# A change to a kernel

A Trainium2 kernel in raw Bass. Each change is traced through the code before it is run; then its result is given, and at the end why.

## The inputs

From the reference program:

~~~python
D_MODEL = 2048
BATCH = 1
SEQ = 256
DEPTH = 2
GRID_W = 64
CTX_LEN = 256
HEAD_DIM = 128
A_Q_HEADS = 8
A_KV_HEADS = 2
B_Q_HEADS = 8
B_KV_HEADS = 2
WINDOW = 128
ATTN_BLOCK = 128
ROPE_THETA = 10000.0
AXIS_DIM = HEAD_DIM // 2
Q_WIDTH = (A_Q_HEADS + B_Q_HEADS) * HEAD_DIM
KV_WIDTH = (A_KV_HEADS + B_KV_HEADS) * HEAD_DIM
ATTN_IN_WIDTH = Q_WIDTH + 2 * KV_WIDTH
HYENA_ORDER = 2
HYENA_IN_WIDTH = (HYENA_ORDER + 1) * D_MODEL
SHORT_CONV = 3
FILTER_EMB = 33
FILTER_HIDDEN = 64
DECAY_TARGET = 1e-2
FAST_DECAY_PCT = 0.3
SLOW_DECAY_PCT = 1.5
MAX_DECAY = math.log(DECAY_TARGET) / FAST_DECAY_PCT
MIN_DECAY = math.log(DECAY_TARGET) / SLOW_DECAY_PCT
D_FF = 4 * D_MODEL
N_MOD = 6
N_ATTN_LAYERS = (DEPTH + 1) // 2
N_HYENA_LAYERS = DEPTH // 2
EPS = 1e-6
kernel_name = 'hybrid_swa_axial_hyena_dit_block'
_drawn_inputs = setup_inputs
def setup_inputs(seed: int = 0) -> dict:
    key = jax.random.key(seed)
    ks = iter(jax.random.split(key, 40))
    def nrm(shape, scale):
        return scale * jax.random.normal(next(ks), shape, jnp.float32)
    D = D_MODEL
    NA = N_ATTN_LAYERS
    NH = N_HYENA_LAYERS
    return {
        'x': nrm((BATCH, SEQ, D), 1.0),
        'c': nrm((BATCH, D), 1.0),
        'ctx': nrm((BATCH, CTX_LEN, D), 1.0),
        'c_ctx': nrm((D,), 1.0),
        'mod_w': nrm((DEPTH, D, N_MOD * D), 0.5 * D ** -0.5),
        'mod_b': nrm((DEPTH, N_MOD * D), 0.01),
        'norm_mix_g': 1.0 + nrm((DEPTH, D), 0.02),
        'norm_mlp_g': 1.0 + nrm((DEPTH, D), 0.02),
        'attn_w_in': nrm((NA, D, ATTN_IN_WIDTH), D ** -0.5),
        'attn_w_out': nrm((NA, Q_WIDTH, D), Q_WIDTH ** -0.5),
        'attn_sink': nrm((NA, A_Q_HEADS), 1.0),
        'attn_q_norm': 1.0 + nrm((NA, HEAD_DIM), 0.02),
        'attn_k_norm': 1.0 + nrm((NA, HEAD_DIM), 0.02),
        'hy_w_in': nrm((NH, D, HYENA_IN_WIDTH), D ** -0.5),
        'hy_b_in': nrm((NH, HYENA_IN_WIDTH), 0.01),
        'hy_conv_w': nrm((NH, SHORT_CONV, HYENA_IN_WIDTH), SHORT_CONV ** -0.5),
        'hy_conv_b': nrm((NH, HYENA_IN_WIDTH), 0.01),
        'hy_f_w1': nrm((NH, FILTER_EMB, FILTER_HIDDEN), FILTER_EMB ** -0.5),
        'hy_f_b1': nrm((NH, FILTER_HIDDEN), 0.1),
        'hy_f_freq1': 1.0 + nrm((NH, FILTER_HIDDEN), 0.02),
        'hy_f_w2': nrm((NH, FILTER_HIDDEN, FILTER_HIDDEN), FILTER_HIDDEN ** -0.5),
        'hy_f_b2': nrm((NH, FILTER_HIDDEN), 0.1),
        'hy_f_freq2': 1.0 + nrm((NH, FILTER_HIDDEN), 0.02),
        'hy_f_w3': nrm((NH, FILTER_HIDDEN, HYENA_ORDER * D), FILTER_HIDDEN ** -0.5),
        'hy_skip': nrm((NH, HYENA_ORDER, D), 0.5),
        'hy_w_out': nrm((NH, D, D), D ** -0.5),
        'hy_b_out': nrm((NH, D), 0.01),
        'mlp_w1': nrm((DEPTH, D, D_FF), D ** -0.5),
        'mlp_w2': nrm((DEPTH, D_FF, D), D_FF ** -0.5),
        'final_g': 1.0 + nrm((D,), 0.02),
    }
def setup_inputs(seed=0):
    import zlib
    import numpy as np
    out = dict(_drawn_inputs(seed))
    spreads = {}
    factors = {'norm_mix_g': 2.884,
     'norm_mlp_g': 4.523,
     'attn_sink': 64.0,
     'attn_q_norm': 8.0,
     'attn_k_norm': 8.0,
     'hy_b_in': 12.164,
     'hy_conv_b': 12.977,
     'hy_f_freq1': 4.704,
     'hy_f_freq2': 5.087,
     'hy_b_out': 200.0,
     'final_g': 24.79}
    for name, (base, spread) in spreads.items():
        noise = np.random.default_rng([zlib.crc32(name.encode()), seed]).standard_normal(out[name].shape)
        drawn = base * np.exp(spread * noise) if base else spread * noise
        out[name] = jnp.asarray(drawn.astype(out[name].dtype))
    for name, factor in factors.items():
        out[name] = (out[name] * factor).astype(out[name].dtype)
    return out
~~~

## The kernel

This version passes the check below. Parts that the changes do not touch are left out, as marked.

~~~python
import math
from contextlib import ExitStack
import numpy as np
import concourse.bass as bass
from concourse import mybir
P = 128
D = 2048
TOK = 256
KB = D // P
D_FF = 4 * D
GRID_W = 64
HEAD = 128
# ... lines 13 to 26 left out
N_MOD = 6
UNIT_KB = 4
# ... lines 29 to 35 stand in the diff
ACT = mybir.ActivationFunctionType
ALU = mybir.AluOpType
AX = mybir.AxisListType
ds = bass.ds
# ... lines 40 to 48 left out
COS, SIN, MASK, N_ROPE = 0, TOK, 2 * TOK, 3 * TOK
# ... lines 50 to 66 left out
    rope = np.concatenate([np.cos(ang), np.sin(ang) * sign, mask.reshape(P, 2 * P)], 1)
# ... lines 68 to 84 left out
def build(nc, a):
    stack = ExitStack()
    def sem(name):
        return stack.enter_context(nc.semaphore(name))
    def sb(name, shape, dt=F32, scope=None):
        return (scope or stack).enter_context(nc.sbuf_tensor(name, shape, dt))
    with stack:
# ... lines 92 to 95 left out
        mod_ctx = sb("mod_ctx", [P, 2 * KB])
        silu = sb("silu", [P, 2 * KB])
        silu_e = sb("silu_e", [P, 2 * KB])
        gain = sb("gain", [P, 2 * KB])
# ... lines 100 to 108 left out
        raw = sb("raw", [P, RING, UNIT_KB, UNIT_COLS])
        w_hi = sb("w_hi", [P, RING, UNIT_KB, UNIT_COLS], F32R)
        w_lo = sb("w_lo", [P, RING, UNIT_KB, UNIT_COLS], F32R)
        slab = sb("slab", [P, RING, SLAB])
# ... lines 113 to 130 left out
        with ExitStack() as mid:
# ... lines 132 to 135 left out
            q_sin = sb("q_sin", [P, 2, TOK], scope=s)
            k_sq = sb("k_sq", [P, 4, TOK], scope=s)
            sm = sb("sm", [P, 2, 4], scope=s)
            v = sb("v", [P, KV_HEADS, 4, HEAD], scope=s)
        lat = sb("lat", [P, KB, 2 * TOK], F32R)
        alt = sb("alt", [P, KB, 2 * TOK], F32R)
        with ExitStack() as s:
            sq = sb("sq", [P, 2, 4, TOK], scope=s)
            hm = sb("hm", [P, 2, 4, TOK], scope=s)
            xc = sb("xc", [P, KB, TOK], scope=s)
            rs_tok = sb("rs_tok", [P, 2 * TOK], scope=s)
            rn = [sb(n, [P, 2 * TOK], scope=s) for n in ("rn_a", "rn_r", "rn_y")]
            rn.append(rn[1])
        with ExitStack() as s:
            q = sb("q", [P, HEADS, TOK], scope=s)
            kt = sb("kt", [P, KV_HEADS, 2 * TOK], scope=s)
            vt = sb("vt", [P, KV_HEADS, 2 * TOK], scope=s)
            rope = sb("rope", [P, N_ROPE], scope=s)
            cos_q, cos_k = sb("cos_q", [P, TOK], scope=s), sb("cos_k", [P, TOK], scope=s)
            swap_q, swap_k = sb("swap_q", [P, P], scope=s), sb("swap_k", [P, P], scope=s)
        with ExitStack() as s:
            u = sb("u", [P, 3, 4, TOK], scope=s)
            z_tok = sb("z_tok", [P, 2, 512], scope=s)
            h_spec = sb("h_spec", [P, 4, 512], scope=s)
            y_spec = sb("y_spec", [P, 4, 512], scope=s)
            fwd = sb("fwd", [P, 2, 2 * NFREQ], scope=s)
            back = sb("back", [P, 4, TOK], scope=s)
        ps = stack.enter_context(nc.psum_tensor("ps", [P, 8, 512], F32))
# ... lines 164 to 170 left out
        in_const, in_vecs, in_x, in_ctx = sem("in_const"), sem("in_vecs"), sem("in_x"), sem("in_ctx")
        in_fw, in_w1, in_feats, in_fwd0 = sem("in_fw"), sem("in_w1"), sem("in_feats"), sem("in_fwd0")
        in_rope = sem("in_rope")
        in_fwd, in_back = sem("in_fwd"), sem("in_back")
        in_w3 = [sem("in_w3_0"), sem("in_w3_1")]
        in_decay = [sem("in_decay_0"), sem("in_decay_1")]
        unit_landed = [sem(f"unit_landed{j}") for j in range(RING)]
        slab_landed = [sem(f"slab_landed{j}") for j in range(RING)]
        hi_ready, split_ready = sem("hi_ready"), sem("split_ready")
# ... lines 180 to 186 stand in the diff
        started = sem("started")
        silu_exp, silu_v = sem("silu_exp"), sem("silu_v")
        tables = sem("tables")
        squares, square_sums = sem("squares"), sem("square_sums")
        rs_v, rs_root = sem("rs_v"), sem("rs_root")
        gains, normed, norm_hi, norm_ready = sem("gains"), sem("normed"), sem("norm_hi"), sem("norm_ready")
        x_hi_added = sem("x_hi_added")
        squared, hidden_hi, hidden_ready = sem("squared"), sem("hidden_hi"), sem("hidden_ready")
        centred, tapped = sem("centred"), sem("tapped")
        hid_mm, hid_v, hid_sin = sem("hid_mm"), sem("hid_v"), sem("hid_sin")
        taps_mm, taps_ready = sem("taps_mm"), sem("taps_ready")
        spec_mm, spec_copied, spec_stored = sem("spec_mm"), sem("spec_copied"), sem("spec_stored")
        vt_turned, v_ready = sem("vt_turned"), sem("v_ready")
        k_swapped, k_v, k_squared, kq_sums, k_spread = (sem(n) for n in (
            "k_swapped", "k_v", "k_squared", "kq_sums", "k_spread"))
        q_swapped, q_v = sem("q_swapped"), sem("q_v")
        scores, scored_v, row_max, exp_done, prob_v, probs_turned, probs_copied = (sem(n) for n in (
            "scores", "scored_v", "row_max", "exp_done", "prob_v", "probs_turned", "probs_copied"))
        scored_w = sem("scored_w")
        head_out, head_hi, head_ready = sem("head_out"), sem("head_hi"), sem("head_ready")
        h_landed = sem("h_landed")
# ... lines 208 to 219 stand in the diff
        M_HY = M_MLP0 + 32
        M_HOUT = M_HY + 16
# ... lines 222 to 226 left out
        class Slabs:
            def __init__(self, layer, halves, per, m4, first_kb=0):
                self.layer, self.halves, self.per, self.m4, self.kb0 = layer, halves, per, m4, first_kb
            def each(self, i, j0, n):
                nh = len(self.halves)
                for j in range(j0, j0 + n):
                    kb = self.kb0 + i * (self.per // nh) + j // nh
                    first = isinstance(kb, int) and kb == 0
                    yield j % RING, self.m4 + i * (self.per // RING) + j // RING, kb, j % nh, self.halves[j % nh], first
        def sp_slabs(e, sl, i, j0, n):
            for slot, m4, kb, _, h, _ in sl.each(i, j0, n):
                e.wait_ge(slabs_used, 4 * m4 + slot + 1)
                e.dma_start(slab[:, slot, :], a["mod_w"][sl.layer, ds(kb * P, P), ds(h * SLAB, SLAB)]
                            ).then_inc(slab_landed[slot], 16)
        def sp_iter(e, T, w, row, col, i, sl):
            for n in range(8):
                e.wait_ge(split_ready, 8 * T + n - 3)
                src = w[ds(row + (n % 4) * UNIT_KB * P, UNIT_KB * P), ds(col + (n // 4) * UNIT_COLS, UNIT_COLS)]
                e.dma_start(raw[:, n % RING], src.rearrange("(k p) n -> p k n", p=P)
                            ).then_inc(unit_landed[n % RING], 16)
# ... lines 247 to 252 stand in the diff
        def pe_iter(e, T, tile, ready, ctx_tile=None):
            for n in range(8):
# ... lines 255 to 260 left out
                for kk in range(UNIT_KB):
                    kb = (n % 4) * UNIT_KB + kk
                    for fb in range(2):
                        cols = slice(fb * P, (fb + 1) * P)
                        for t, bank in ((tile, 2 * g + fb), (ctx_tile, 4 + 2 * g + fb)):
# ... lines 266 to 269 left out
                            mm = e.matmul(ps[:, bank, 0:TOK], w_lo[:, n % RING, kk, cols], t[:, kb, 0:TOK],
                                          start=False, stop=(kb == KB - 1))
                mm.then_inc(units_done, 1)
        def pe_finish(e, sl_count, fin, n_acc):
            e.wait_ge(slabs_used, 4 * sl_count + 4)
            e.wait_ge(mod_ready, fin + 1)
            for h in range(n_acc):
                for b in range(half):
                    mm = e.transpose(ps[:, 4 + 2 * h + b // 4, (b % 4) * P:(b % 4 + 1) * P],
# ... lines 279 to 371 left out
        class Hidden(Readout):
            def __init__(self, i, n_hid):
                self.i, self.n = i, n_hid
            def dve_head(self, e, T, g):
                e.wait_ge(lo_copied, 2 * T + g + 1)
                e.tensor_tensor(sum_sb[:, g], self.bank(g, 0), lo_sum[:, g], ALU.add).then_inc(psum_free, 1)
                e.wait_ge(psum_free, 2 * T + g + 1)
                e.scalar_tensor_tensor(sum_sb[:, g], sum_sb[:, g], 0.0, sum_sb[:, g],
                                       ALU.max, ALU.mult).then_inc(squared, 1)
            def act_tail(self, e, T, g):
                e.wait_ge(squared, self.n + 2 * self.i + g + 1)
                e.activation(alt[:, ds(4 * self.i + 2 * g, 2), 0:TOK], sum_sb[:, g], ACT.Copy).then_inc(hidden_hi, 1)
            def dve_tail(self, e, T, g):
                e.wait_ge(hidden_hi, self.n + 2 * self.i + g + 1)
                f = ds(4 * self.i + 2 * g, 2)
                e.tensor_tensor(alt[:, f, TOK:2 * TOK], sum_sb[:, g], alt[:, f, 0:TOK].bitcast(F32),
                                ALU.subtract).then_inc(hidden_ready, 1)
        class ShortConv(Readout):
            def __init__(self, part, col, n):
                self.part, self.col, self.n = part, col, n
            def act_head(self, e, T, g):
                self.act_wait(e, T, g)
                for fb in range(2):
                    ins = e.activation(lo_sum[:, g, fb], ps[:, 2 * g + fb, TOK:2 * TOK], ACT.Identity,
# ... lines 396 to 400 left out
            def act_tail(self, e, T, g):
                e.wait_ge(psum_free, 2 * T + g + 1)
                for fb in range(2):
                    f = self.col + 2 * g + fb
                    ins = e.activation(u[:, self.part, 2 * g + fb], sum_sb[:, g, fb], ACT.Identity,
                                       bias=vec("conv_b", f), scale=vec("conv_w", 3 * KB + f))
                ins.then_inc(centred, 1)
            def dve_tail(self, e, T, g):
                e.wait_ge(centred, self.n + g + 1)
                for side in range(2):
                    for fb in range(2):
                        o = u[:, self.part, 2 * g + fb]
                        to = o[:, 1:TOK] if side == 0 else o[:, 0:TOK - 1]
                        fr = sum_sb[:, g, fb, 0:TOK - 1] if side == 0 else sum_sb[:, g, fb, 1:TOK]
                        ins = e.scalar_tensor_tensor(to, fr, vec("conv_w", 6 * KB * side + self.col + 2 * g + fb), to,
# ... lines 416 to 424 stand in the diff
                    prev.act_head(e, T - 1, 1)
                if n == 4 and prev:
                    prev.act_tail(e, T - 1, 1)
                if n == 7:
                    cur.act_head(e, T, 0)
        def act_flush(e, T, r):
# ... lines 431 to 439 stand in the diff
                    if finish:
                        dve_finish(e, *finish)
                    if prev:
                        prev.dve_head(e, T - 1, 1)
                if n == 4 and prev:
                    prev.dve_tail(e, T - 1, 1)
                if n >= 4 and sl:
                    r = sl.per // 4
                    dve_slabs(e, sl, i, (n - 4) * r, r)
                if n == 7:
                    cur.dve_head(e, T, 0)
        def dve_flush(e, T, r):
# ... lines 452 to 466 stand in the diff
                e.wait_ge(*w)
            for c in range(4):
                if 4 * k + c >= 2:
                    e.wait_ge(square_sums, 4 * k + c - 1)
                e.activation(sq[:, c % 2], src[:, 4 * c:4 * c + 4, :], ACT.Square).then_inc(squares, 1)
        def pe_stats(e, k):
            for c in range(4):
                e.wait_ge(squares, 4 * k + c + 1)
                for kk in range(4):
                    mm = e.matmul(ps[:, 6, 0:TOK], ones[:], sq[:, c % 2, kk, :],
                                  start=(c == 0 and kk == 0), stop=(c == 3 and kk == 3))
                mm.then_inc(square_sums, 1)
        def dve_rsqrt(e, r, sums, n, scale, eps, out, *waits, temps=(rs_a, rs_r, rs_y, rs_t)):
# ... lines 480 to 490 left out
            e.tensor_scalar(Tm, Tm, -0.5, 1.5, ALU.mult, ALU.add).then_inc(rs_v, 1)
# ... lines 492 to 495 left out
            e.wait_ge(rs_v, 6 * r + 2)
            e.activation(temps[2][:, 0:n], temps[1][:, 0:n], ACT.Sqrt).then_inc(rs_root, 1)
# ... lines 498 to 537 stand in the diff
        SL_OUT = Slabs(0, [7, 10], 8, M_OUT)
        SL_UP0 = Slabs(0, [11], 4, M_MLP0)
# ... lines 540 to 552 left out
        def _(e):
# ... lines 554 to 558 left out
            e.wait_ge(started, 1)
            with e.Fori(0, 2) as cc:
# ... lines 561 to 569 stand in the diff
                            e.wait_ge(taps_ready, 2 * c + 2)
                            e.dma_start(decay[:, par], a["decay"][ds(c, 1)].rearrange("a p t n -> (a p) t n")
                                        ).then_inc(in_decay[par], 16)
# ... lines 573 to 578 stand in the diff
            sp_call(e, T_KV, 2, a["attn_w_in"], 0, KV_COL, SL_KV)
            for n in range(8):
# ... lines 581 to 598 left out
            mlp(1, T_MLP1, 0, None, None)
            with e.Fori(1, w_ff) as q_:
# ... lines 601 to 611 stand in the diff
            e.sem_inc(taps_mm, 4)
            e.sem_inc(scores, 1)
            e.sem_inc(mod_cols, 1)
# ... lines 615 to 622 left out
            e.wait_ge(in_fwd0, 16)
# ... lines 624 to 635 stand in the diff
                    for o in range(2):
                        if o == 0:
                            e.wait_ge(start_summed, c + 1)
                        pe_slab(c, 3 * o)
# ... lines 640 to 642 left out
                        for tb in range(2):
                            mm = e.matmul(ps[:, tb, :], hid_2[:, tb * P:(tb + 1) * P], w3[:, par, o, :],
# ... lines 645 to 650 stand in the diff
                            for tb in range(2):
                                e.transpose(ps[:, 6 + b // 2, (b % 2) * TOK + tb * P:(b % 2) * TOK + (tb + 1) * P],
                                            taps[:, o, tb, b * P:(b + 1) * P], ident)
                        for f in range(4):
                            e.wait_ge(spec_copied, 4 * (2 * c + o) + f + 1)
                            for kb in range(2):
                                mm = e.matmul(ps[:, 2 + f % 2, :], fwd0[:, kb, f * P:(f + 1) * P], taps[:, o, kb, :],
                                              start=(kb == 0), stop=(kb == 1))
                            mm.then_inc(spec_mm, 1)
# ... lines 660 to 666 stand in the diff
                                        (acc, acc_odd)[par][:, w, b * P:(b + 1) * P], ident)
                    for b in range(half):
                        mm = e.transpose(ps[:, 0, 2 * b:2 * b + 2], rows[:, b * P:(b + 1) * P], ident[0:2, 0:2])
                    mm.then_inc(start_turned, 1)
            e.wait_ge(sq_summed, 10)
            for c in range(4):
                mm = e.matmul(ps[:, 1, :], ones[:], sum_sq[:, c, :], start=(c == 0), stop=(c == 3))
            mm.then_inc(square_sums, 8)
# ... lines 675 to 684 left out
            for h in range(KV_HEADS):
                for tb in range(4):
                    mm = e.transpose(ps[:, h, tb * P:(tb + 1) * P], vt[:, h, tb * P:(tb + 1) * P], ident)
                mm.then_inc(vt_turned, 1)
            for pr in range(2):
                e.wait_ge(tables, 5)
                for h in range(2):
                    mm = e.matmul(ps[:, 4 + pr, h * TOK:(h + 1) * TOK], swap_k[:] if pr else swap,
# ... lines 693 to 816 left out
        def _(e):
# ... lines 818 to 828 left out
            with e.Fori(0, 4) as c:
                for o in range(2):
# ... lines 831 to 842 left out
                    if o == 0:
                        e.wait_ge(sq_summed, 2 * c + 2)
                        for k, (src, landed) in enumerate(((x, in_x), (xc, in_ctx))):
                            e.wait_ge(landed, 16 * (c + 1))
                            e.activation(sq[:, k], src[:, ds(4 * c, 4), :], ACT.Square).then_inc(squares, 1)
                e.activation(rows[:].rearrange("w (b n) -> w b n", b=2), ps[0:2, 4:6, :], ACT.Copy).then_inc(rows_copied, 1)
# ... lines 849 to 857 stand in the diff
            for h in range(2):
# ... lines 859 to 865 left out
            for h in range(KV_HEADS):
                e.wait_ge(vt_turned, h + 1)
                e.activation(v[:, h].rearrange("p a d -> p (a d)"), ps[:, h, :], ACT.Copy).then_inc(v_ready, 1)
            act_root(e, 2, 8)
            act_root(e, 3, 16)
            def act_heads(kv, n, pair):
                def soft(j):
# ... lines 873 to 877 left out
                    ins = e.activation(probs[:, j % 2, :], ps[:, 1 + j % 2, :], ACT.Exp, bias=m[:, 0:1], scale=scale,
                                       accum_out=m[:, 1:2])
                    if kv < 2:
                        ins = e.activation(m[:, 2:3], vec("sink", h), ACT.Exp, bias=m[:, 0:1])
# ... lines 882 to 888 left out
                def head(h):
                    e.wait_ge(head_out, 2 * n + h + 1 + 2)
                    e.activation(alt[:, ds(4 * kv + 2 * pair + h, 1), 0:TOK], ps[:, 5 + h:6 + h, 0:TOK],
                                 ACT.Copy).then_inc(head_hi, 1)
# ... lines 893 to 902 left out
            for kv in range(KV_HEADS):
                with e.Fori(0, 2) as pair:
                    act_heads(kv, 2 * kv + pair, pair)
# ... lines 906 to 912 stand in the diff
                with e.Fori(1, w_ff) as q_:
                    mlp(layer, q_, Gated((G2, G4)[layer], 3, (OUT_M0, OUT_M1)[layer] + 8 * (q_ - 1)))
                T = (T_MLP0, T_MLP1)[layer]
                act_flush(e, T + 31, Gated((G2, G4)[layer], 3, (OUT_M0, OUT_M1)[layer] + 24))
            r = act_call(e, T_OUT, 4, None, lambda i: Gated(G1, i, OUT_0))
# ... lines 918 to 928 stand in the diff
            with e.Fori(0, 4) as c:
                prev = None
                for k, part in enumerate((2, 0, 1)):
                    cur = ShortConv(k, part * KB + 4 * c, 6 * c + 2 * k)
                    act_iter(e, T_HY + 3 * c + k, prev, cur)
                    prev = cur
                act_flush(e, T_HY + 3 * c + 2, prev)
                for o in range(2):
                    s_ = 2 * c + o
                    e.wait_ge(turned, s_ + 1)
                    e.activation(z_tok[:], ps[:, 0:2, :], ACT.Copy).then_inc(tok_ready, 1)
                e.wait_ge(conv_v, 6 * c + 6)
                e.activation(alt[:, ds(4 * c, 4), 0:TOK], u[:, 0], ACT.Copy).then_inc(z_hi, 1)
            e.wait_ge(gains, 4)
            r = act_call(e, T_HOUT, 4, None, lambda i: Gated(G3, i, OUT_H, bias=True))
# ... lines 944 to 950 stand in the diff
        @block.vector
        def _(e):
# ... lines 953 to 960 stand in the diff
            e.sem_inc(start_summed, 1)
            e.sem_inc(spec_stored, 16)
            e.sem_inc(q_v, 3)
            e.sem_inc(probs_turned, 2)
            e.sem_inc(head_ready, 2)
            e.sem_inc(head_out, 2)
            e.sem_inc(spec_v, 6)
            e.memset(ones[:], 1.0).then_inc(started, 1)
            e.wait_ge(silu_exp, 1)
            e.tensor_scalar(silu_e[:], silu_e[:], 1.0, None, ALU.add).then_inc(silu_v, 1)
# ... lines 971 to 992 left out
            with e.Fori(0, 2) as cc:
                for par in range(2):
                    c = 2 * cc + par
                    sums = (acc, acc_odd)[par]
                    mine = [j for j in range(16) if j not in PE_SLABS]
                    for r, j in enumerate(mine):
                        if r in (1, 6):
                            o = r // 6
# ... lines 1001 to 1020 stand in the diff
                                        sq[:, k].rearrange("p k t -> p t k"), AX.X, ALU.add).then_inc(sq_summed, 1)
                    e.wait_ge(start_turned, c + 1)
                    for w in range(2):
                        ins = e.tensor_reduce(mod_part[:, w], ps[:, 4 + 2 * w:6 + 2 * w, :].rearrange(
                            "p a (b k) -> p (a b) k", k=P), AX.X, ALU.add)
                    ins.then_inc(silu_v, 1)
# ... lines 1027 to 1033 stand in the diff
            ins.then_inc(mod_ready, 1)
            e.sem_inc(mod_summed, 1)
            dve_rsqrt(e, 0, ps[:, 1, :], 2 * TOK, 1.0 / D, EPS, rs_tok[:], (square_sums, 8), temps=rn)
# ... lines 1037 to 1046 stand in the diff
            dve_flush(e, T_KV + 1, KeysValues(vt))
            e.wait_ge(in_rope, 16)
# ... lines 1049 to 1052 left out
            e.tensor_scalar(swap_q[:], swap, qn, None, ALU.mult).then_inc(tables, 1)
            e.tensor_scalar(swap_k[:], swap, kn, None, ALU.mult).then_inc(tables, 1)
# ... lines 1055 to 1073 left out
            for h in range(2):
                kl, kc = kt[:, 2 + h, 0:TOK], kt[:, 2 + h, TOK:2 * TOK]
                e.tensor_tensor(kl, kl, ps[:, h, 0:TOK], ALU.mult)
                ins = e.scalar_tensor_tensor(kc, kc, kn, ps[:, h, TOK:2 * TOK], ALU.mult, ALU.mult)
# ... lines 1078 to 1146 left out
            r = dve_call(e, T_OUT, 4, None, lambda i: Gated(G1, i, OUT_0), SL_OUT,
                         (FIN_ATT, [mod_col(0, 8), mod_col(0, 9)]))
            dve_flush(e, T_OUT + 3, r)
            dve_finish(e, FIN_OUT, [mod_col(0, 7), mod_col(0, 10)])
# ... lines 1151 to 1161 stand in the diff
                mlp(0, q_, Gated(G2, 3, OUT_M0 + 8 * (q_ - 1)), sl_mlp0(q_, 0), sl_mlp0(q_, 1),
                    (FIN_MLP0 + 2 * q_ - 1, [mod_col(1, 2 * q_ - 2)]), (FIN_MLP0 + 2 * q_, [mod_col(1, 2 * q_ - 1)]))
            dve_flush(e, T_MLP0 + 31, Gated(G2, 3, OUT_M0 + 24))
            dve_finish(e, FIN_MLP0 + 7, [mod_col(1, 6)])
            dve_rsqrt(e, 5, ps[:, 6, 0:TOK], TOK, 1.0 / D, EPS, rs_tok[:, 0:TOK], (square_sums, 16), temps=rn)
# ... lines 1167 to 1173 stand in the diff
                    cur = ShortConv(k, part * KB + 4 * c, 6 * c + 2 * k)
                    dve_iter(e, T_HY + 3 * c + k, prev, cur, k, sl_hy(c))
                    prev = cur
# ... lines 1177 to 1179 left out
                for o in range(2):
                    s_ = 2 * c + o
                    e.wait_ge(z_spec, s_ + 1)
                    e.wait_ge(h_landed, 16 * (s_ + 1))
# ... lines 1184 to 1195 left out
                    for fb in range(4):
                        ins = e.tensor_scalar(z[:, fb], z[:, fb], vec("skip", o * KB + 4 * c + fb), None, ALU.mult)
# ... lines 1198 to 1200 left out
                    for fb in range(4):
                        ins = e.scalar_tensor_tensor(z[:, fb], ps[:, fb // 2, (fb % 2) * TOK:(fb % 2 + 1) * TOK],
                                                     rs_filter[:, ds(o * KB + 4 * c + fb, 1)], z[:, fb],
                                                     ALU.mult, ALU.add)
                    ins.then_inc(conv_v, 1)
# ... lines 1206 to 1208 left out
                e.tensor_tensor(alt[:, ds(4 * c, 4), TOK:2 * TOK], z, alt[:, ds(4 * c, 4), 0:TOK].bitcast(F32),
                                ALU.subtract).then_inc(z_ready, 1)
                dve_finish(e, FIN_HY + c, [mod_col(1, 7 + c)])
            r = dve_call(e, T_HOUT, 4, None, lambda i: Gated(G3, i, OUT_H), SL_HOUT)
            dve_flush(e, T_HOUT + 3, r)
            dve_finish(e, FIN_HOUT, [mod_col(1, 11)])
# ... lines 1215 to 1229 stand in the diff
def kernel(**inputs):
    import concourse.bacc as bacc
# ... lines 1232 to 1250 left out
    for layer in range(2):
# ... lines 1252 to 1260 left out
~~~

## The check

Each version is built for the chip and then run in the instruction-level simulator with its race detector on. The run must end, and the outputs must be finite and agree with the reference within bounds. A version can fail by a data race, a semaphore race, a deadlock, NaN or inf, wrong values, a read of memory that it has not written, or a refusal by the build. The simulator fills memory that was never written with NaN and refuses most reads of bytes that still belong to an earlier tile.

## Change 1, to the kernel above

~~~diff
--- before.py
+++ after.py
@@ -29,7 +29,8 @@
 UNIT_COLS = 256
 SLAB = 1024
 RING = 4
-PE_SLABS = (1, 4, 7, 10, 12)
+PE_SLABS = (1, 4, 7, 10, 12, 14)
+START_RING = 8
 MAGIC = 1.5 * 2.0 ** 23
 F32 = mybir.dt.float32
 F32R = mybir.dt.float32r
@@ -180,7 +181,8 @@
         units_done = sem("units_done")
         lo_copied, psum_free = sem("lo_copied"), sem("psum_free")
         slabs_used, acc_ready = sem("slabs_used"), sem("acc_ready")
-        slab_free = [sem(f"slab_free{j}") for j in range(RING)]
+        start_landed = [sem(f"start_landed{j}") for j in range(START_RING)]
+        start_free = [sem(f"start_free{j}") for j in range(START_RING)]
         rows_copied, start_turned, start_summed = sem("rows_copied"), sem("start_turned"), sem("start_summed")
         sq_summed = sem("sq_summed")
         mod_cols, mod_ready, mod_summed = sem("mod_cols"), sem("mod_ready"), sem("mod_summed")
@@ -208,12 +210,12 @@
         turned, tok_ready, z_spec, spec_v, y_back = (sem(n) for n in (
             "turned", "tok_ready", "z_spec", "spec_v", "y_back"))
         conv_v, z_hi, z_ready = sem("conv_v"), sem("z_hi"), sem("z_ready")
-        out_v, stored = sem("out_v"), sem("stored")
+        stored = [sem(f"stored{c}") for c in range(4)]
         T_Q, T_KV, T_OUT, T_MLP0 = 1, 5, 7, 11
         T_HY = T_MLP0 + 32
         T_HOUT = T_HY + 12
         T_MLP1 = T_HOUT + 4
-        M_START, M_Q = 0, 16
+        M_Q = 0
         M_KV, M_ATT = M_Q + 8, M_Q + 12
         M_OUT = M_ATT + 8
         M_MLP0 = M_OUT + 8
@@ -247,6 +249,9 @@
                 if sl and n >= 4:
                     r = sl.per // 4
                     sp_slabs(e, sl, i, (n - 4) * r, r)
+        def start_slot(j):
+            j %= START_RING
+            return slab[:, j] if j < RING else raw[:, j - RING].rearrange("p k n -> p (k n)")
         def sp_call(e, T, n, w, row, col, sl):
             with e.Fori(0, n) as i:
                 sp_iter(e, T + i, w, row, col + i * 512, i, sl)
@@ -416,9 +421,13 @@
                                                      ALU.mult, ALU.add)
                     ins.then_inc(tapped, 1)
                     e.wait_ge(tapped, 2 * (self.n + g) + side + 1)
-        def act_iter(e, T, prev, cur):
+        def act_iter(e, T, prev, cur, norm=None, ctx_chunk=None):
             for n in range(8):
                 act_split(e, T, n)
+                if norm and n < 4:
+                    act_norm_hi(e, norm[0], norm[4], n)
+                if ctx_chunk is not None and n == 5:
+                    act_norm_hi(e, 1, alt, ctx_chunk)
                 if n == 0 and prev:
                     prev.act_tail(e, T - 1, 0)
                 if n == 3 and prev:
@@ -431,9 +440,17 @@
             r.act_tail(e, T, 0)
             r.act_head(e, T, 1)
             r.act_tail(e, T, 1)
-        def dve_iter(e, T, prev, cur, i, sl, finish=None):
+        def dve_iter(e, T, prev, cur, i, sl, finish=None, norm=None, ctx_chunk=None):
             for n in range(8):
+                if norm and n < 4:
+                    dve_normalise(e, *norm[:4], n)
+                if ctx_chunk is not None and n == 5:
+                    dve_normalise(e, *NORM_CTX[:4], ctx_chunk)
                 dve_split(e, T, n)
+                if norm and n < 4:
+                    dve_norm_lo(e, norm[0], norm[4], n)
+                if ctx_chunk is not None and n == 5:
+                    dve_norm_lo(e, 1, alt, ctx_chunk)
                 if n == 0 and prev:
                     prev.dve_tail(e, T - 1, 0)
                 if n == 3:
@@ -452,15 +469,17 @@
             r.dve_tail(e, T, 0)
             r.dve_head(e, T, 1)
             r.dve_tail(e, T, 1)
-        def act_call(e, T, n, prev, kind):
-            act_iter(e, T, prev, kind(0))
+        def act_call(e, T, n, prev, kind, norm=None):
+            with_ctx = norm is not None and norm[0] == 0
+            act_iter(e, T, prev, kind(0), norm, 0 if with_ctx else None)
             with e.Fori(1, n) as i:
-                act_iter(e, T + i, kind(i - 1), kind(i))
+                act_iter(e, T + i, kind(i - 1), kind(i), None, i if with_ctx else None)
             return kind(n - 1)
-        def dve_call(e, T, n, prev, kind, sl, finish=None):
-            dve_iter(e, T, prev, kind(0), 0, sl, finish)
+        def dve_call(e, T, n, prev, kind, sl, finish=None, norm=None):
+            with_ctx = norm is not None and norm[0] == 0
+            dve_iter(e, T, prev, kind(0), 0, sl, finish, norm, 0 if with_ctx else None)
             with e.Fori(1, n) as i:
-                dve_iter(e, T + i, kind(i - 1), kind(i), i, sl)
+                dve_iter(e, T + i, kind(i - 1), kind(i), i, sl, None, None, i if with_ctx else None)
             return kind(n - 1)
         def act_stats(e, k, src, *waits):
             for w in waits:
@@ -498,40 +517,41 @@
         def factors(k):
             at = TOK * (k == 1)
             return rs_tok[:, at:at + TOK].rearrange("p (a t) -> p a t", a=1).to_broadcast([P, 4, TOK])
+        def norm_part(k, c):
+            return hm[:, 0 if k == 1 else c % 2]
         def dve_normalise(e, k, src, gains_ap, shift_ap, c):
-            h = hm[:, c % 2]
-            e.tensor_tensor(h, src[:, 4 * c:4 * c + 4, :], factors(k),
+            h = norm_part(k, c)
+            if k == 1:
+                e.wait_ge(norm_ready, 4 + c)
+            elif c >= 2 and shift_ap is not None:
+                e.wait_ge(norm_ready, 4 * k + c - 1)
+            e.tensor_tensor(h, src[:, ds(4 * c, 4), :], factors(k),
                             ALU.mult).then_inc(normed, 1)
             e.wait_ge(normed, 8 * k + 2 * c + 1)
             for kk in range(4):
-                kb = 4 * c + kk
+                kb = ds(4 * c + kk, 1)
                 if shift_ap is None:
-                    ins = e.tensor_scalar(h[:, kk], h[:, kk], gains_ap[:, kb:kb + 1], None, ALU.mult)
+                    ins = e.tensor_scalar(h[:, kk], h[:, kk], gains_ap[:, kb], None, ALU.mult)
                 else:
-                    ins = e.tensor_scalar(h[:, kk], h[:, kk], gains_ap[:, kb:kb + 1], shift_ap[:, kb:kb + 1],
+                    ins = e.tensor_scalar(h[:, kk], h[:, kk], gains_ap[:, kb], shift_ap[:, kb],
                                           ALU.mult, ALU.add)
             ins.then_inc(normed, 1)
         def dve_norm_lo(e, k, dst, c):
             e.wait_ge(norm_hi, 4 * k + c + 1)
-            e.tensor_tensor(dst[:, 4 * c:4 * c + 4, TOK:2 * TOK], hm[:, c % 2],
-                            dst[:, 4 * c:4 * c + 4, 0:TOK].bitcast(F32), ALU.subtract).then_inc(norm_ready, 1)
-        def dve_norm(e, k, src, gains_ap, shift_ap, dst):
-            for c in range(4):
-                if c >= 2:
-                    e.wait_ge(norm_ready, 4 * k + c - 1)
-                dve_normalise(e, k, src, gains_ap, shift_ap, c)
-                if c:
-                    dve_norm_lo(e, k, dst, c - 1)
-            dve_norm_lo(e, k, dst, 3)
-        def act_norm(e, k, dst):
-            for c in range(4):
-                e.wait_ge(normed, 8 * k + 2 * c + 2)
-                e.activation(dst[:, 4 * c:4 * c + 4, 0:TOK], hm[:, c % 2], ACT.Copy).then_inc(norm_hi, 1)
+            e.tensor_tensor(dst[:, ds(4 * c, 4), TOK:2 * TOK], norm_part(k, c),
+                            dst[:, ds(4 * c, 4), 0:TOK].bitcast(F32), ALU.subtract).then_inc(norm_ready, 1)
+        def act_norm_hi(e, k, dst, c):
+            e.wait_ge(normed, 8 * k + 2 * c + 2)
+            e.activation(dst[:, ds(4 * c, 4), 0:TOK], norm_part(k, c), ACT.Copy).then_inc(norm_hi, 1)
         def dve_gain(e, n, dst, scale_cols, g):
             e.scalar_tensor_tensor(dst, scale_cols, 1.0, g, ALU.add, ALU.mult).then_inc(gains, 1)
             e.wait_ge(gains, n)
         def mods(layer, s_):
             return mod[:, (layer * N_MOD + s_) * KB:(layer * N_MOD + s_ + 1) * KB]
+        NORM_X = (0, x, gain[:, 0:KB], mods(0, 0), lat)
+        NORM_CTX = (1, xc, gain[:, KB:2 * KB], mod_ctx[:, 0:KB], alt)
+        NORM_MLP = ((2, x, gain[:, 0:KB], mods(0, 3), lat), (4, x, gain[:, 0:KB], mods(1, 3), lat))
+        NORM_HY = (3, x, gain[:, 0:KB], mods(1, 0), lat)
         SL_Q = Slabs(0, [4, 5], 8, M_Q)
         SL_KV = Slabs(0, [6], 8, M_KV)
         SL_ATT = [Slabs(0, [8, 9], 4, M_ATT + n, 2 * n) for n in range(8)]
@@ -561,9 +581,9 @@
                 for par in range(2):
                     c = 2 * cc + par
                     for j in range(16):
-                        e.wait_ge(slab_free[j % RING], 4 * c + j // RING + 1)
-                        e.dma_start(slab[:, j % RING, :], a["mod_w"][0, j * P:(j + 1) * P, ds(c * SLAB, SLAB)]
-                                    ).then_inc(slab_landed[j % RING], 16)
+                        e.wait_ge(start_free[j % START_RING], 2 * c + j // START_RING + 1)
+                        e.dma_start(start_slot(j), a["mod_w"][0, j * P:(j + 1) * P, ds(c * SLAB, SLAB)]
+                                    ).then_inc(start_landed[j % START_RING], 16)
                         if j == 1:
                             e.wait_ge(taps_mm, 2 * c + 2)
                             e.dma_start(w3[:, par], a["w3"][:, :, ds(512 * c, 512)]).then_inc(in_w3[par], 16)
@@ -573,6 +593,8 @@
                         if j in (4, 7):
                             name, dst, signal = (("x", x, in_x), ("ctx", xc, in_ctx))[j // 7]
                             e.dma_start(dst[:, ds(4 * c, 4), :], a[name][:, ds(4 * c, 4), :]).then_inc(signal, 16)
+            for j in range(START_RING):
+                e.wait_ge(start_free[j], 4 * 2 + 1)
             sp_call(e, T_Q, 4, a["attn_w_in"], 0, 0, SL_Q)
             e.wait_ge(norm_ready, 8)
             e.dma_start(rope[:], a["rope"]).then_inc(in_rope, 16)
@@ -601,11 +623,9 @@
                 mlp(1, T_MLP1 + 8 * q_, q_, None, None)
             for c in range(4):
                 e.wait_ge(normed, 8 * 5 + 2 * c + 2)
-                e.dma_start(a["y"][:, 4 * c:4 * c + 4, :], hm[:, c % 2]).then_inc(stored, 16)
-                if c == 1:
-                    e.wait_ge(stored, 2 * 16)
-                    e.sem_inc(out_v, 1)
-            e.wait_ge(stored, 4 * 16)
+                e.dma_start(a["y"][:, 4 * c:4 * c + 4, :], hm[:, c % 2]).then_inc(stored[c], 16)
+            for c in range(4):
+                e.wait_ge(stored[c], 16)
         @block.tensor
         def _(e):
             e.sem_inc(units_done, 8)
@@ -624,12 +644,12 @@
             e.wait_ge(in_const, 16)
             def pe_slab(c, r):
                 j = PE_SLABS[r]
-                e.wait_ge(slab_landed[j % RING], 16 * (4 * c + j // RING + 1))
+                e.wait_ge(start_landed[j % START_RING], 16 * (2 * c + j // START_RING + 1))
                 pair = silu[:].rearrange("p (w k) -> p w k", w=2)[:, :, j]
                 for b in range(2):
-                    mm = e.matmul(ps[0:2, 4 + b, :], pair, slab[:, j % RING, b * 512:(b + 1) * 512],
+                    mm = e.matmul(ps[0:2, 4 + b, :], pair, start_slot(j)[:, b * 512:(b + 1) * 512],
                                   start=(r == 0), stop=(r == len(PE_SLABS) - 1))
-                mm.then_inc(slab_free[j % RING], 1)
+                mm.then_inc(start_free[j % START_RING], 1)
             with e.Fori(0, 2) as cc:
                 for par in range(2):
                     c = 2 * cc + par
@@ -645,6 +665,8 @@
                                           start=True, stop=True)
                         mm.then_inc(taps_mm, 1)
                         pe_slab(c, 3 * o + 1)
+                        if o == 1:
+                            pe_slab(c, 5)
                         e.wait_ge(taps_ready, 2 * c + o + 5)
                         e.wait_ge(spec_copied, 4 * (2 * c + o) + 2)
                         for b in range(4):
@@ -660,7 +682,7 @@
                         if o == 0:
                             pe_slab(c, 2)
                     e.wait_ge(rows_copied, c + 1)
-                    e.wait_ge(slab_free[3], 4 * c + 5)
+                    e.wait_ge(start_free[15 % START_RING], 2 * c + 3)
                     for w in range(2):
                         for b in range(half):
                             e.transpose(ps[:, 4 + 2 * w + b // 4, (b % 4) * P:(b % 4 + 1) * P],
@@ -849,9 +871,7 @@
             act_root(e, 0, 2 * TOK, rn)
             act_root(e, 1, 32)
             e.wait_ge(spec_stored, 9 * 16)
-            act_norm(e, 0, lat)
-            act_norm(e, 1, alt)
-            r = act_call(e, T_Q, 4, None, Queries)
+            r = act_call(e, T_Q, 4, None, Queries, NORM_X)
             act_iter(e, T_KV, r, KeysValues(kt))
             act_iter(e, T_KV + 1, KeysValues(kt), KeysValues(vt))
             act_flush(e, T_KV + 1, KeysValues(vt))
@@ -906,7 +926,8 @@
             def mlp(layer, q_, prev):
                 T = (T_MLP0, T_MLP1)[layer] + 8 * q_
                 h0, n_out = 32 * layer + 8 * q_, (OUT_M0, OUT_M1)[layer] + 8 * q_
-                r = act_call(e, T, 4, prev, lambda i: Hidden(i, h0))
+                norm = NORM_MLP[layer] if prev is None else None
+                r = act_call(e, T, 4, prev, lambda i: Hidden(i, h0), norm)
                 return act_call(e, T + 4, 4, r, lambda i: Gated((G2, G4)[layer], i, n_out))
             def mlps(layer):
                 r = mlp(layer, 0, None)
@@ -918,11 +939,11 @@
             act_flush(e, T_OUT + 3, r)
             act_stats(e, 2, x, (psum_free, 2 * T_MLP0))
             act_root(e, 4, TOK, rn)
-            act_norm(e, 2, lat)
             mlps(0)
             act_stats(e, 3, x, (psum_free, 2 * T_HY))
             act_root(e, 5, TOK, rn)
-            act_norm(e, 3, lat)
+            for c in range(4):
+                act_norm_hi(e, 3, lat, c)
             e.wait_ge(norm_ready, 16)
             e.dma_start(fwd[:], a["fwd"]).then_inc(in_fwd, 16)
             e.dma_start(back[:], a["back"]).then_inc(in_back, 16)
@@ -944,7 +965,6 @@
             act_flush(e, T_HOUT + 3, r)
             act_stats(e, 4, x, (psum_free, 2 * T_MLP1))
             act_root(e, 6, TOK, rn)
-            act_norm(e, 4, lat)
             mlps(1)
             act_stats(e, 5, x, (psum_free, 2 * (T_MLP1 + 32)))
             act_root(e, 7, TOK, rn)
@@ -953,8 +973,8 @@
             e.sem_inc(split_ready, 8)
             e.sem_inc(psum_free, 2)
             e.sem_inc(slabs_used, 4)
-            for j in range(RING):
-                e.sem_inc(slab_free[j], 1)
+            for j in range(START_RING):
+                e.sem_inc(start_free[j], 1)
             e.sem_inc(mod_ready, 1)
             e.sem_inc(taps_ready, 4)
             e.sem_inc(sq_summed, 2)
@@ -1001,20 +1021,20 @@
                             e.wait_ge(taps_mm, 2 * c + o + 5)
                             e.wait_ge(in_decay[par], 16 * (cc + 1))
                             e.tensor_tensor(taps[:, o], ps[:, 0:2, :], decay[:, par], ALU.mult).then_inc(taps_ready, 1)
-                        e.wait_ge(slab_landed[j % RING], 16 * (4 * c + j // RING + 1))
-                        s_ = slab[:, j % RING]
+                        e.wait_ge(start_landed[j % START_RING], 16 * (2 * c + j // START_RING + 1))
+                        s_ = start_slot(j)
                         if r == 0:
                             e.tensor_scalar(sums[:, 0], s_, silu[:, 0:1], None, ALU.mult).then_inc(acc_ready, 1)
                             e.tensor_scalar(sums[:, 1], s_, silu[:, KB:KB + 1], None,
-                                            ALU.mult).then_inc(slab_free[j % RING], 1)
+                                            ALU.mult).then_inc(start_free[j % START_RING], 1)
                         else:
                             before = mine[r - 1]
                             e.wait_ge(acc_ready, len(mine) * c + r)
                             e.scalar_tensor_tensor(sums[:, 0], s_, silu[:, j:j + 1], sums[:, 0],
                                                    ALU.mult, ALU.add).then_inc(acc_ready, 1)
-                            e.wait_ge(slab_free[before % RING], 4 * c + before // RING + 2)
+                            e.wait_ge(start_free[before % START_RING], 2 * c + before // START_RING + 2)
                             e.scalar_tensor_tensor(sums[:, 1], s_, silu[:, KB + j:KB + j + 1], sums[:, 1],
-                                                   ALU.mult, ALU.add).then_inc(slab_free[j % RING], 1)
+                                                   ALU.mult, ALU.add).then_inc(start_free[j % START_RING], 1)
                     for k in range(2):
                         e.wait_ge(squares, 2 * c + k + 1)
                         e.tensor_reduce(sum_sq[:, ds(c, 1), k * TOK:(k + 1) * TOK].rearrange("p a t -> p (a t)"),
@@ -1027,7 +1047,6 @@
                     e.wait_ge(silu_v, 4 + c)
                     e.tensor_tensor(start_part[:, :, ds(half * c, half)], mod_part[:],
                                     ps[:, 0, 0:2 * half].rearrange("p (b w) -> p w b", w=2), ALU.add).then_inc(start_summed, 1)
-            e.sem_inc(slabs_used, 4 * M_Q)
             e.wait_ge(start_summed, 5)
             for w, dst in enumerate((mod, mod_ctx)):
                 ins = e.tensor_tensor(dst[:, 0:2 * KB], start_part[:, w], vec("mod_b", 0, 2 * KB), ALU.add)
@@ -1037,10 +1056,8 @@
             dve_rsqrt(e, 1, tap_sums[:], 32, 1.0, EPS, rs_filter[:], (rows_copied, 4))
             e.wait_ge(mod_ready, 2)
             dve_gain(e, 1, gain[:, 0:KB], mods(0, 1), vec("mix_g", 0, KB))
-            dve_norm(e, 0, x, gain[:, 0:KB], mods(0, 0), lat)
             dve_gain(e, 2, gain[:, KB:2 * KB], mod_ctx[:, KB:2 * KB], vec("mix_g", 0, KB))
-            dve_norm(e, 1, xc, gain[:, KB:2 * KB], mod_ctx[:, 0:KB], alt)
-            r = dve_call(e, T_Q, 4, None, Queries, SL_Q)
+            r = dve_call(e, T_Q, 4, None, Queries, SL_Q, None, NORM_X)
             dve_finish(e, FIN_Q, [mod_col(0, 4), mod_col(0, 5)])
             dve_iter(e, T_KV, r, KeysValues(kt), 0, SL_KV)
             dve_iter(e, T_KV + 1, KeysValues(kt), KeysValues(vt), 1, SL_KV)
@@ -1151,11 +1168,11 @@
             dve_rsqrt(e, 4, ps[:, 6, 0:TOK], TOK, 1.0 / D, EPS, rs_tok[:, 0:TOK], (square_sums, 12), temps=rn)
             e.wait_ge(mod_ready, FIN_OUT + 2)
             dve_gain(e, 3, gain[:, 0:KB], mods(0, 4), vec("mlp_g", 0, KB))
-            dve_norm(e, 2, x, gain[:, 0:KB], mods(0, 3), lat)
             def mlp(layer, q_, prev, sl_up, sl_down, fin_before, fin_mid):
                 T = (T_MLP0, T_MLP1)[layer] + 8 * q_
                 h0, n_out = 32 * layer + 8 * q_, (OUT_M0, OUT_M1)[layer] + 8 * q_
-                r = dve_call(e, T, 4, prev, lambda i: Hidden(i, h0), sl_up, fin_before)
+                norm = NORM_MLP[layer] if prev is None else None
+                r = dve_call(e, T, 4, prev, lambda i: Hidden(i, h0), sl_up, fin_before, norm)
                 return dve_call(e, T + 4, 4, r, lambda i: Gated((G2, G4)[layer], i, n_out), sl_down, fin_mid)
             mlp(0, 0, None, SL_UP0, sl_mlp0(0, 1), None, (FIN_MLP0, [mod_col(0, 11)]))
             with e.Fori(1, w_ff) as q_:
@@ -1167,7 +1184,11 @@
             e.wait_ge(mod_ready, FIN_HY + 1)
             e.tensor_tensor(gate_bias[:], mods(1, 2), vec("b_out", 0, KB), ALU.mult)
             dve_gain(e, 4, gain[:, 0:KB], mods(1, 1), vec("mix_g", KB, KB))
-            dve_norm(e, 3, x, gain[:, 0:KB], mods(1, 0), lat)
+            for c in range(4):
+                dve_normalise(e, *NORM_HY[:4], c)
+                if c:
+                    dve_norm_lo(e, 3, lat, c - 1)
+            dve_norm_lo(e, 3, lat, 3)
             with e.Fori(0, 4) as c:
                 prev = None
                 for k, part in enumerate((2, 0, 1)):
@@ -1215,15 +1236,14 @@
             dve_rsqrt(e, 6, ps[:, 6, 0:TOK], TOK, 1.0 / D, EPS, rs_tok[:, 0:TOK], (square_sums, 20), temps=rn)
             e.wait_ge(mod_ready, FIN_HOUT + 2)
             dve_gain(e, 5, gain[:, 0:KB], mods(1, 4), vec("mlp_g", KB, KB))
-            dve_norm(e, 4, x, gain[:, 0:KB], mods(1, 3), lat)
             mlp(1, 0, None, None, None, None, None)
             with e.Fori(1, w_ff) as q_:
                 mlp(1, q_, Gated(G4, 3, OUT_M1 + 8 * (q_ - 1)), None, None, None, None)
             dve_flush(e, T_MLP1 + 31, Gated(G4, 3, OUT_M1 + 24))
             dve_rsqrt(e, 7, ps[:, 6, 0:TOK], TOK, 1.0 / D, EPS, rs_tok[:, 0:TOK], (square_sums, 24), temps=rn)
             for c in range(4):
-                if c == 2:
-                    e.wait_ge(out_v, 1)
+                if c >= 2:
+                    e.wait_ge(stored[c - 2], 16)
                 dve_normalise(e, 5, x, vec("final_g", 0, KB), None, c)
 def columns(v):
     return v.reshape(-1, P).T
~~~

### Trace

1. Hunks in order.
- `PE_SLABS` gains 14; `START_RING = 8`.
- `slab_free` becomes `start_landed`/`start_free`, eight each; `out_v` goes and `stored` becomes four semaphores.
- `M_Q` drops from 16 to 0; `M_START` goes.
- `start_slot` maps slots 4-7 onto `raw`.
- `act_iter`/`dve_iter` take `norm` and `ctx_chunk`; the call helpers pass them.
- `dve_norm`/`act_norm` go; `norm_part` pins k == 1 to `hm[:, 0]`.
- SP, PE and DVE start loops use the new ring; SP waits for all slots.
- Output stores wait per chunk.
- The norms for Q and both MLPs move into the first iterations; the hyena norm stays separate.

2. Start ring counts. `start_free` starts at 1. Each slot serves two slabs per c, one increment each. SP waits `2 * c + j // START_RING + 1`: c=0, j=0 needs 1; j=8 needs 2, met by slab 0; c=3, j=15 needs 8. The closing wait is `4 * 2 + 1` = 9 = 1 + 8. Slot 7 holds slab 7 (PE) and then 15 (DVE); 15 is loaded only after 7 is freed, so mixed-engine increments are ordered. The transposes' wait of 2c+3 needs both. `start_landed` has one DMA in flight per slot, reaching 16(2c+1), 16(2c+2). These agree.

3. PE slabs. `pe_slab` runs r = 0,1,2 for o=0 and 3,4,5 for o=1, with start at 0 and stop at 5, in banks 4 and 5. `mine` is 0,2,3,5,6,8,9,11,13,15, ten entries, so `acc_ready` reaches 10c + r before each wait. Does slab 14 on PE make a cycle? It needs slot 6, freed by DVE's r=4. The DVE's tap wait is at r=6 and needs the o=1 `taps_mm`, raised before slabs 12 and 14. SP's slot 4 for 12 needs PE's slab 4, earlier. No cycle.

4. `raw` as slab. One slot is 4 * 256 = 1024 floats, which is `SLAB`. The first weight load into `raw` follows the SP waits of 9 on every slot, so every slab reader is finished. With `M_Q = 0` the first `slabs_used` wait is slot+1 <= 4, met by `sem_inc(slabs_used, 4)`; the removed `4 * M_Q` increment goes with it, and `slab_landed` now starts fresh. The body of `dve_slabs` is left out.

5. Does interleaving deadlock? At n < 4 the DVE normalises, splits, then waits `norm_hi`; ACT splits, then waits `normed`. The DVE's split needs ACT's split of the same n, which precedes ACT's wait. Four ring slots cover n=0..3 without PE's progress, so all four chunks finish. The printed tail of `pe_iter` is consistent with chunk n serving unit n, though its wait is left out. For ctx chunk c the wait `4 + c` is met: chunk 0 needs 4, chunk 3 needs 7. No hang is visible.

6. Moved norms lengthen the life of `hm`, `xc` and `rs_tok`. Who else owns those bytes? These buffers sit in a scope that closes before the scope of `q`, `kt`, `vt` and `rope` opens, so both start at one base. First scope: `sq` 2*4*256*4 = 8 KiB at 0-8; `hm` at 8-16; `xc` at 16-32; `rs_tok` at 32-34. Second: `q`, 16 heads of 1 KiB, at 0-16; `kt` 16-24; `vt` 24-32; `rope` from 32.

7. `xc` under `kt`/`vt`: the KV readouts come after the ctx matmuls, which need all ctx chunks. `rope` is loaded after `norm_ready` 8, which follows the last read of `rs_tok`. Both close.

8. `hm` under `q`: `hm[:, 0]` at 8-12 KiB is `q` heads 8-11; `hm[:, 1]` is heads 12-15. The Q call has four iterations of 512 columns, four heads each, so iteration 2 yields heads 8-11. Formerly both norms ended before the Q loop. Now ctx chunk i is normalised inside iteration i, at n == 5.

9. By hand. i=0 and i=1: chunks 0 and 1 use `hm[:, 0]`; the heads produced are 0-7, over `sq`, which is dead. i=2: chunk 2 uses `hm[:, 0]` at n=5, and `dve_norm_lo` has waited for ACT's read; `cur.dve_head` of Queries(2) group 0 follows at n=7. i=3: `prev` is Queries(2); its tail for group 0 is at n=0, its head for group 1 at n=3, its tail at n=4. Then at n=5 `dve_normalise(e, *NORM_CTX[:4], 3)` writes 4 KiB of `hm[:, 0]`, over the bytes of heads 8-11.

10. Might Queries keep its result elsewhere until later? Its body is left out, but the only printed home for all sixteen heads is `q`. `sum_sb` is shared by group and reused each iteration, so heads 8-11 must have left it by the next heads. The fixed half therefore destroys them; nothing printed rewrites `q` from the projection before attention.

11. Is it a reported race? The DVE queue is strict FIFO in the Trainium skill's PSUM page. If the DVE writes `q`, the two overlapping writes are in order on one engine; if ACT writes it, the order would depend on left-out waits. `dve_normalise` waits only on `norm_ready` 7, from chunk 2, so a race report is possible. The data are finite either way: heads 8-11 become normalised context.

12. Other moved norms. For MLP0 `hm` overlies `q` after attention has ended; for MLP1 it overlies `u`/`z_tok` after the hyena layer. `x` is not written until the Gated call. The output path waits `stored[c - 2]` at 16 before reusing an `hm` half, one DMA per semaphore. These close.

13. The forecast rests on step 9. The overwrite of four query heads follows from program order on the DVE, and finite wrong values are its sure effect. A race report ranks second because it depends on unseen writers.

Verdict before the run: it gives wrong values (chance of passing: 20 in 100).

### Result

The version failed with a data race.

~~~text
RaceCondition: Single-core race (core 0)
WRITE(hm) without proper synchronization with prior op WRITE(q) which is DVE instruction #242, but this WRITE is only synchronized with DVE instructions through #238.
Prior Instruction I-8870 : DVE TensorScalarPtr out=[dt.float32@q_set:R[DVE_tmp_8868][[4096, 128], [1, 512]]] in=[dt.float32@ps_set+1024:[[4096, 128], [512, 2], [1, 256]], 0.08838834764831845, dt.float32@lo_sum_set+512:[[1024, 128], [1, 512]]] op0=AluOpType.mult reverse0=False op1=AluOpType.add reverse1=False apply_transpose=False is_tensor_scalar_addr=False is_scalar_tensor_tensor=True is_tensor_tensor_scan=False negate_second_output=False  update:S[psum_free]++1
Current Instruction I-8900 : DVE TensorTensor out=[dt.float32@hm_set:[[2048, 128], [1, 1024]]] in=[dt.float32@xc_set:R[DVE_tmp_8905][[4096, 128], [1, 1024]], dt.float32@rs_tok_set+256:[[512, 128], [0, 4], [1, 256]]] op=AluOpType.mult  update:S[normed]++1
~~~

## Trying a fix

Step 9 found it. The current I-8900 writes `hm[:, 0]`, 1024 elements; the prior I-8870, DVE #242, wrote 512 elements of `q` from group 1, and #238 bounds the ordering. Context scratch needs bytes dead through iteration 3's n == 5: `hm[:, 1]`, under heads 12-15, written from n == 7.

~~~diff
--- before.py
+++ after.py
@@ -465,4 +465,6 @@
                     dve_slabs(e, sl, i, (n - 4) * r, r)
                 if n == 7:
+                    if ctx_chunk is not None:
+                        e.wait_ge(norm_ready, 5 + ctx_chunk)
                     cur.dve_head(e, T, 0)
         def dve_flush(e, T, r):
@@ -519,5 +521,5 @@
             return rs_tok[:, at:at + TOK].rearrange("p (a t) -> p a t", a=1).to_broadcast([P, 4, TOK])
         def norm_part(k, c):
-            return hm[:, 0 if k == 1 else c % 2]
+            return hm[:, 1 if k == 1 else c % 2]
         def dve_normalise(e, k, src, gains_ap, shift_ap, c):
             h = norm_part(k, c)
~~~

Chunk 3 leaves `hm[:, 1]` before heads 12 and 13 arrive, and the new wait confirms its last DVE read. Chunk 0's wait for 4 covers the x chunk that used that half. `norm_ready` reaches 5 + chunk from the preceding DVE instruction, so no cycle appears. Heads 8-11 then meet only scratch finished in iteration 0. The main risk is a second fault in left-out waits, such as those in `pe_iter`, which the first race hid. Chance of passing: 83 in 100.

The patched version passed the check.

The run confirms the move to `hm[:, 1]` together with the new wait; neither was tested alone, and the patched version was not run on a chip. The increment that the new wait needs comes from `dve_norm_lo` at n == 5, not from the instruction just before the wait: the splits of n == 6 and 7 stand between. It is still earlier in the same queue, so the wait makes no cycle. Which heads lie on which half follows step 8; the body of `Queries` is left out, and the message holds the offset of the write to `q` in a register. It cures the fault: context scratch shares bytes only with heads 12-15, written after its last use. The interleaving is kept. The wait also runs in iterations 0 to 2, where no head written next lies on that half, so there it is more order than needed.

## Why change 1 failed

The deciding rule is the one behind the message: two DVE writes to the same bytes need a completion wait or an explicit drain between them. Before the change, `dve_norm(e, 1, xc, ...)` finished before `dve_call(e, T_Q, ...)`, so no scratch write could follow a head. A wait alone, with the scratch still in `hm[:, 0]`, could answer the message but would not save the heads.

The results on a chip would be wrong too: by the code's own order, finished heads 8-11 are replaced by normalised context. Not run.

The trace in hindsight. Steps 6 to 9 found the overlap and the iteration, but step 11 weighed "the two overlapping writes are in order on one engine" against a race report. It took FIFO issue for ordered completion. The printed code says otherwise: `Hidden.dve_head` puts `e.wait_ge(psum_free, 2 * T + g + 1)` between two DVE instructions on `sum_sb`, and `dve_normalise` waits on `normed` between its own. The Trainium skill's VectorE page also says the DRAIN is not a visibility fence, though its measured cases are reads after writes.

Step 13 ranked wrong values above a data race, though the detector stopped the run at the write, before any output was compared. Step 10 had heads passing through `sum_sb` first; the message shows the DVE writing `q` straight from `ps` and `lo_sum`, in the instruction that raises `psum_free`.

To carry over. When work on a scratch buffer moves into a loop whose result is allocated over it, compare byte ranges trip by trip. An overlap between two writes on one VectorE queue counts as a race for this detector unless a semaphore wait or an explicit drain covers the first write's completion. Such a wait or drain only orders the writes: where the first result is still to be read, the second write must go to other bytes or wait until that result has been read.
